# A change to a kernel

A Trainium2 kernel in Tile. Each change is traced through the code before it is run; then its result is given, and at the end why.

## The inputs

From the reference program:

~~~python
D_MODEL = 2048
BATCH = 1
SEQ = 256
DEPTH = 1
N_MEM = 256
HG_HEADS = 16
HG_KDIM = 128
HG_VDIM = 128
D_HG = HG_HEADS * HG_KDIM
D_HG_V = HG_HEADS * HG_VDIM
M2_HEADS = 32
M2_HEADDIM = 64
D_M2 = M2_HEADS * M2_HEADDIM
M2_GROUPS = 8
M2_DSTATE = 128
M2_CONV = 4
D_XBC = D_M2 + 2 * M2_GROUPS * M2_DSTATE
CHUNK = 64
XA_HEADS = 4
XA_HEADDIM = D_MODEL // XA_HEADS
D_FF = 5632
FFN_CONV = 3
NORM_EPS = 1e-6
M2_NORM_EPS = 1e-5
LB_FLOOR = 1e-30
IN_SPLITS = (D_HG, D_HG, D_HG_V, D_HG_V, D_M2, D_XBC, M2_HEADS, D_MODEL, D_MODEL)
N_IN = D_HG + D_HG + D_HG_V + D_HG_V + D_M2 + D_XBC + M2_HEADS + D_MODEL + D_MODEL
kernel_name = "hybrid_hgrn2_mamba2_gated_xattn_convglu"
_drawn_inputs = setup_inputs
def setup_inputs(seed: int = 0) -> dict:
    key = jax.random.key(seed)
    ks = jax.random.split(key, 32)
    L = DEPTH
    f32 = jnp.float32
    def nrm(k, shape, scale):
        return jax.random.normal(k, shape, f32) * scale
    dt0 = jnp.exp(jax.random.uniform(ks[8], (L, M2_HEADS), f32) * (math.log(0.1) - math.log(0.001))
                  + math.log(0.001))
    return {
        "x": nrm(ks[0], (BATCH, SEQ, D_MODEL), 1.0),
        "mem": nrm(ks[1], (BATCH, N_MEM, D_MODEL), 1.0),
        "mix_norm_g": 1.0 + nrm(ks[2], (L, D_MODEL), 0.02),
        "w_in": nrm(ks[3], (L, D_MODEL, N_IN), D_MODEL ** -0.5),
        "hg_lb_logits": 1.0 + nrm(ks[4], (L, D_HG), 0.3),
        "hg_norm_g": 1.0 + nrm(ks[5], (L, D_HG_V), 0.02),
        "m2_conv_w": nrm(ks[6], (L, M2_CONV, D_XBC), M2_CONV ** -0.5),
        "m2_conv_b": nrm(ks[7], (L, D_XBC), 0.02),
        "m2_dt_bias": dt0 + jnp.log(-jnp.expm1(-dt0)),
        "m2_A_log": jnp.log(jax.random.uniform(ks[9], (L, M2_HEADS), f32, 1.0, 16.0)),
        "m2_D": 1.0 + nrm(ks[10], (L, M2_HEADS), 0.1),
        "m2_norm_g": 1.0 + nrm(ks[11], (L, D_M2), 0.02),
        "w_branch_hg": nrm(ks[12], (L, D_HG_V, D_MODEL), D_HG_V ** -0.5),
        "w_branch_m2": nrm(ks[13], (L, D_M2, D_MODEL), D_M2 ** -0.5),
        "w_out": nrm(ks[14], (L, D_MODEL, D_MODEL), D_MODEL ** -0.5),
        "mem_norm_g": 1.0 + nrm(ks[15], (D_MODEL,), 0.02),
        "xa_norm_g": 1.0 + nrm(ks[16], (L, D_MODEL), 0.02),
        "xa_wq": nrm(ks[17], (L, D_MODEL, D_MODEL), D_MODEL ** -0.5),
        "xa_wkv": nrm(ks[18], (L, D_MODEL, 2 * D_MODEL), D_MODEL ** -0.5),
        "xa_wo": nrm(ks[19], (L, D_MODEL, D_MODEL), D_MODEL ** -0.5),
        "ffn_norm_g": 1.0 + nrm(ks[20], (L, D_MODEL), 0.02),
        "ffn_w_up": nrm(ks[21], (L, D_MODEL, 2 * D_FF), D_MODEL ** -0.5),
        "ffn_conv_w": nrm(ks[22], (L, FFN_CONV, D_FF), FFN_CONV ** -0.5),
        "ffn_conv_b": nrm(ks[23], (L, D_FF), 0.02),
        "ffn_w_down": nrm(ks[24], (L, D_FF, D_MODEL), D_FF ** -0.5),
        "final_norm_g": 1.0 + nrm(ks[25], (D_MODEL,), 0.02),
    }
def setup_inputs(seed=0):
    import zlib
    import numpy as np
    out = dict(_drawn_inputs(seed))
    spreads = {}
    factors = {'hg_norm_g': 5.746,
     'm2_conv_b': 4.096,
     'm2_norm_g': 6.069,
     'mem_norm_g': 8.0,
     'xa_norm_g': 8.0,
     'ffn_norm_g': 4.325,
     'ffn_conv_b': 6.233,
     'final_norm_g': 2.725}
    for name, (base, spread) in spreads.items():
        noise = np.random.default_rng([zlib.crc32(name.encode()), seed]).standard_normal(out[name].shape)
        drawn = base * np.exp(spread * noise) if base else spread * noise
        out[name] = __import__('jax').numpy.asarray(drawn.astype(out[name].dtype))
    for name, factor in factors.items():
        out[name] = (out[name] * factor).astype(out[name].dtype)
    return out
~~~

## The kernel

This version passes the check below. Parts that the changes do not touch are left out, as marked.

~~~python
from contextlib import ExitStack
import numpy as np
import concourse.bass as bass
import concourse.tile as tile
from concourse import mybir
from concourse._compat import with_exitstack
F32 = mybir.dt.float32
F32R = mybir.dt.float32r
I32 = mybir.dt.int32
U8 = mybir.dt.uint8
AF = mybir.ActivationFunctionType
ALU = mybir.AluOpType
AX = mybir.AxisListType
PSUM = bass.MemoryType.PSUM
DRAM = bass.MemoryType.DRAM
P = 128
T = 256
D = 2048
KD = D // P
FF = 5632
KF = FF // P
HEADS = 16
GROUPS = 8
EPS = 1e-6
M2_EPS = 1e-5
LN2 = 0.6931471805599453
LEVELS = (1, 2, 4, 8, 16, 32, 64)
PCOLS = {}
_off = 0
for _n, _w in (("mem_g", KD), ("mix_g", KD), ("xa_g", KD), ("ffn_g", KD),
               ("hg_g", KD), ("m2_g", KD), ("lb", KD), ("m2_cw", 128), ("m2_cb", 32),
               ("m2_d", KD), ("f_cw", KF * 3), ("f_cb", KF), ("dtb", 1), ("alog", 1)):
    PCOLS[_n] = (_off, _w)
    _off += _w
NPAR = _off
SMALL = 5
B = 32
NS = 6
FG = 10
NST = 7
def down_steps(half):
    rest = list(range(NST, KF // 2))
    if half:
        rest = rest[-4:] + rest[:-4]
    steps = []
    for s, ordinary in enumerate((3, 2, 1, 2, 1, 1, 1) if half else (2, 2, 2, 2, 2, 2, 1)):
        steps += [(False, rest.pop(0)) for _ in range(ordinary)] + [(True, s)]
    return steps + [(False, k) for k in rest]
MASKW = SMALL * B
CONSTW = P + T + P + B
@with_exitstack
def hybrid_trunk(ctx, tc, xT, memT, par, cst, msk, w_k0, w_ka, w_va, w_hg, w_hv, w_hog, w_ghg, w_bhg, w_dt,
                 w_z, w_m2, w_gm2, w_bm2, w_out, w_q, w_o, w_ug, w_uv, w_ut, w_dn, fin_g, outT):
    nc = tc.nc
    V, S, G, PE = nc.vector, nc.scalar, nc.gpsimd, nc.tensor
    cp = ctx.enter_context(tc.tile_pool(name="cp", bufs=1))
    dp = ctx.enter_context(tc.tile_pool(name="dp", bufs=1, space=DRAM))
    big = ctx.enter_context(tc.tile_pool(name="big", bufs=1))
    wp = ctx.enter_context(tc.tile_pool(name="wp", bufs=3))
    pj = ctx.enter_context(tc.tile_pool(name="pj", bufs=4, space=PSUM))
    pl = ctx.enter_context(tc.tile_pool(name="pl", bufs=2, space=PSUM))
    pm_ = ctx.enter_context(tc.tile_pool(name="pmisc", bufs=2, space=PSUM))
    pin = []
    def mm(*args, **kwargs):
        ins = PE.matmul(*args, **kwargs)
        if pin:
            tc.keep_in_program_order(ins)
    order = [w_ka[n] for n in range(KD - NS)]
    order += [w_hv[0, i] for i in range(4)] + [w_hog[0, i] for i in range(4)]
    for h in range(1, HEADS, 2):
        order += [w_hg[h - 1 + i // 2, i % 2] for i in range(4)]
        q = h // 4 + 1
        tok = w_ghg[h % 4 // 2] if q == HEADS // 4 else w_hog[q] if h % 4 == 1 else w_hv[q]
        order += [tok[i] for i in range(4)]
    order += [w_dt[0]] + [w_z[0, i] for i in range(4)] + [w_m2[0, i] for i in range(4)]
    for c in range(4):
        order += [w_ghg[c, i] for i in range(4) if c >= 2] + [w_bhg[c, i] for i in range(4)]
    for g in range(1, GROUPS):
        order += [w_z[g // 2, i] for i in range(4) if g % 2 == 0] + [w_m2[g, i] for i in range(4)]
    order += [w[c, i] for w in (w_gm2, w_bm2) for c in range(4) for i in range(4)]
    order += [w_out[n] for n in range(KD)]
    order += [w_q[n] for n in range(KD)]
    order += [w_va[g, i] for g in range(4) for i in range(4)]
    order += [w_o[n] for n in range(KD)]
    order += [w[p, i] for p in range(FG) for w in (w_uv, w_ug) for i in range(4)]
    order += [w_ut[c, i] for c in range(KF - 4 * FG) for i in range(2)]
    order += [w_dn[i, j] for i in range(2) for j in range(KF // 2)]
    sums = {len(order) - KF + KF // 2 * i + j for i in range(2)
            for j, (seven, _) in enumerate(down_steps(i)) if seven}
    AHEAD = 2
    WB = 5
    ready = []
    state = {"issued": 0, "used": 0}
    def halves(w, c, d, table=None):
        raw, cols, parts = w
        half = (cols // 256) * 128
        a, b = (0, half) if c < half else (half, cols)
        if c == a:
            hi = wp.tile([P, 1024], F32R, name="hi", bufs=WB)
            lo = wp.tile([P, 1024], F32R, name="lo", bufs=WB)
            parts.append((a, b, hi, lo))
        _, _, hi, lo = parts[-1]
        if table:
            with tc.tile_critical():
                nc.scalar.preload_act_table_set(table)
                S.copy(out=hi[:, c - a:d - a], in_=raw[:, c:d])
        else:
            S.copy(out=hi[:, c - a:d - a], in_=raw[:, c:d])
        V.tensor_tensor(out=lo[:, c - a:d - a], in0=raw[:, c:d],
                        in1=hi[:, c - a:d - a].bitcast(F32), op=ALU.subtract)
    def fetch(pool=wp, name="raw", bufs=3):
        src = order[state["issued"]]
        state["issued"] += 1
        w = (pool.tile([P, 2048], F32, name=name, bufs=bufs), src.shape[1], [])
        return src, w
    def issue():
        seven = state["issued"] in sums
        src, w = fetch()
        cols = w[1]
        nc.sync.dma_start(out=w[0][:, 0:cols], in_=src)
        if seven:
            ready.append(seven_forms(w[0]))
            return
        half = (cols // 256) * 128
        last = state["issued"] == len(order) - KF // 2 + 2
        halves(w, 0, half, "natural_log_exp_and_others" if last else None)
        halves(w, half, cols)
        ready.append(w[2])
    def seven_forms(raw):
        b11, b22, b12, b21 = [raw[:, 512 * i:512 * (i + 1)] for i in range(4)]
        forms = []
        def both(c, d):
            hi = wp.tile([P, 1024], F32R, name="hi", bufs=WB)
            lo = wp.tile([P, 1024], F32R, name="lo", bufs=WB)
            S.copy(out=hi[:, 0:d - c], in_=raw[:, c:d])
            V.tensor_tensor(out=lo[:, 0:d - c], in0=raw[:, c:d], in1=hi[:, 0:d - c].bitcast(F32),
                            op=ALU.subtract)
            forms.extend((hi[:, i:i + 512], lo[:, i:i + 512]) for i in range(0, d - c, 512))
# ... lines 139 to 148 left out
    def step():
        pin.append(True)
        for gen in list(background):
            if next(gen, False) is False:
                background.remove(gen)
        pin.pop()
    def drain():
        while background:
            step()
    def pause(n):
        for _ in range(n):
            yield True
    def prefetch(ahead):
        while state["issued"] < min(state["used"] + ahead, len(order)):
            issue()
    def weights():
        step()
        prefetch(1 + AHEAD)
        state["used"] += 1
        parts = ready.pop(0)
        return parts if state["used"] - 1 in sums else viewer(parts)
    def viewer(parts):
        def view(j, width):
            for a, b, hi, lo in parts:
                if a <= j * width < b:
                    o = j * width - a
                    return hi[:, o:o + width], lo[:, o:o + width]
        return view
    def hl_run(ps, parts, first, last, low_first=False):
        n = len(parts) - 1
        if low_first:
            for i, (_, wl, hl) in enumerate(parts):
                mm(ps[:, 0:T], lhsT=wl, rhs=hl[:, 0:T], start=first and i == 0, stop=False,
                   skip_group_check=True)
            for i, (wh, _, hl) in enumerate(parts):
                mm(ps, lhsT=wh, rhs=hl, start=False, stop=last and i == n, skip_group_check=True)
            return
        for i, (wh, _, hl) in enumerate(parts):
            mm(ps, lhsT=wh, rhs=hl, start=first and i == 0, stop=False)
        for i, (_, wl, hl) in enumerate(parts):
            mm(ps[:, 0:T], lhsT=wl, rhs=hl[:, 0:T], start=False, stop=last and i == n)
    def mm_run(ps, w, items, first, last, low_first=False):
        hl_run(ps, [(*w(j, P), hl) for j, hl in items], first, last, low_first)
    def project(hl):
        w = weights()
        ps = pj.tile([P, 512], F32, name="proj")
        mm_run(ps, w, [(k, hl[:, k, :]) for k in range(KD)], True, True, state["used"] % 2 == 0)
        return ps
    def project_tok(hl):
        ps = [pj.tile([P, 512], F32, name="proj") for _ in range(2)]
# ... lines 199 to 210 left out
    def join(pool, ps, out):
        tmp = pool.tile([P, T], F32, name="jt", bufs=2)
        S.copy(out=tmp, in_=ps[:, T:2 * T])
        V.tensor_tensor(out=out, in0=ps[:, 0:T], in1=tmp, op=ALU.add)
    def join_add(pool, ps, res, out):
        tmp = pool.tile([P, T], F32, name="jt", bufs=2)
        V.tensor_tensor(out=out, in0=ps[:, 0:T], in1=res, op=ALU.add)
        S.copy(out=tmp, in_=ps[:, T:2 * T])
        V.tensor_tensor(out=out, in0=out, in1=tmp, op=ALU.add)
    def split_scaled(dst, src, g):
        S.activation(out=dst[:, 0:T], in_=src, func=AF.Copy, scale=g)
        V.scalar_tensor_tensor(out=dst[:, T:2 * T], in0=src, scalar=g, in1=dst[:, 0:T].bitcast(F32),
                               op0=ALU.mult, op1=ALU.subtract)
    def split(dst, src):
        S.copy(out=dst[..., 0:T], in_=src)
        V.tensor_tensor(out=dst[..., T:2 * T], in0=src, in1=dst[..., 0:T].bitcast(F32), op=ALU.subtract)
    def rsqrt(out, ps, scale, eps_t):
        S.activation(out=out, in_=ps, func=AF.Ln, bias=eps_t, scale=scale)
        S.activation(out=out, in_=out, func=AF.Exp, scale=-0.5)
    def sumsq(pool, acc, src, first):
        if first:
            S.activation(out=acc, in_=src, func=AF.Square)
        else:
            sq = pool.tile([P, T], F32, name="sq", bufs=2)
            S.activation(out=sq, in_=src, func=AF.Square)
            V.tensor_tensor(out=acc, in0=acc, in1=sq, op=ALU.add)
    def row_rsqrt(pool, out, acc):
        ps = pm_.tile([P, 512], F32, name="misc")
        mm(ps[:, 0:T], lhsT=ones, rhs=acc, start=True, stop=True)
        rsqrt(out, ps[:, 0:T], 1.0 / D, eps_t)
    def col_rsqrt(out, acc):
        ps = pm_.tile([P, 512], F32, name="misc")
        for g in range(2):
            mm(ps[:, g:g + 1], lhsT=acc[:, g * P:(g + 1) * P], rhs=ones[:, 0:1],
                      start=True, stop=True)
        rsqrt(out, ps[:, 0:2], 1.0 / D, eps_t)
    def to_squares(yq, n, name):
        yd = dp.tile([n * B, T], F32, name=name, bufs=4)
        for b in range(P // B):
            G.dma_start(out=yd.rearrange("(n i) (b f) -> b i n f", i=B, b=P // B)[b],
                        in_=yq[b * B:(b + 1) * B, :].rearrange("i (n f) -> i n f", n=n))
        return yd
    def turned(pool, y, n, name):
        yq = pool.tile([P, 64 * n], F32, name="yq", bufs=2)
        V.transpose(out=yq, in_=y)
        return to_squares(yq, n, name)
    def in_order(x):
        return x.rearrange("p (b q t) -> p q b t", q=2, t=B)
    def split_in_order(dst, yc):
        hi, lo = [dst[:, o:o + T].rearrange("p (q b t) -> p q b t", q=2, t=B) for o in (0, T)]
        S.copy(out=hi, in_=in_order(yc))
        V.tensor_tensor(out=lo, in0=in_order(yc), in1=hi.bitcast(F32), op=ALU.subtract)
    s1 = big.tile([P, KD, 512], F32R, name="s1")
    s2 = big.tile([P, KD, 512], F32R, name="s2")
    par_t = cp.tile([P, NPAR], F32, name="par_t")
    cst_t = cp.tile([P, CONSTW], F32, name="cst_t")
    msk_t = cp.tile([P, MASKW], U8, name="msk_t")
    ones = cp.tile([P, P], F32, name="ones")
    both_eps = cp.tile([P, 2], F32, name="eps_t")
# ... lines 270 to 273 left out
    def pc(name, i=0, n=1):
        o, _ = PCOLS[name]
        return par_t[:, o + i:o + i + n]
# ... lines 277 to 280 left out
    kT_d = dp.tile([P, 8, T], F32, name="kT_d")
    h2_d = dp.tile([KD, P, T], F32, name="h2_d")
    rows_d = dp.tile([T, D], F32, name="rows_d")
    cum_d = dp.tile([32, T], F32, name="cum_d")
    r_mc = cp.tile([P, 2], F32, name="r_mc")
    with tc.tile_pool(name="st", bufs=1) as st:
        mraw = st.tile([P, KD, T], F32, name="mraw")
        xraw = big.tile([P, KD, T], F32, name="h")
        mski = st.tile([P, MASKW], I32, name="mski")
        macc = st.tile([P, T], F32, name="macc")
        xacc = st.tile([P, T], F32, name="xacc")
        r_mb = st.tile([P, T], F32, name="r_mb")
        r_xb = st.tile([P, T], F32, name="r_xb")
        nc.scalar.dma_start(out=par_t[:, 0:7 * KD], in_=par[:, 0:7 * KD])
        nc.scalar.preload_act_table_set("natural_log_exp_and_others")
        wps = pm_.tile([P, 512], F32, name="misc")
        for _ in range(8):
            mm(wps[:, 0:P], lhsT=ones, rhs=ones, start=True, stop=True)
        pss = [pj.tile([P, 512], F32, name="proj") for _ in range(4)] \
            + [pl.tile([P, 512], F32, name="lev") for _ in range(NS - 4)]
        W = NS * P
        def first_block(k, raw):
            split_scaled(s1[:, k, :], mraw[:, k, :], pc("mem_g", k))
            hi = wp.tile([P, 1024], F32R, name="hi", bufs=WB)
            lo = wp.tile([P, 1024], F32R, name="lo", bufs=WB)
            for c, d in ((0, W // 2), (W // 2, W)) if k < 2 else ((0, W),):
                S.copy(out=hi[:, c:d], in_=raw[:, c:d])
                V.tensor_tensor(out=lo[:, c:d], in0=raw[:, c:d], in1=hi[:, c:d].bitcast(F32),
                                op=ALU.subtract)
            sumsq(st, macc, mraw[:, k, :], k == 0)
            return hi, lo
        def column(n, k):
            c = slice(n * P, (n + 1) * P)
            return parts[k][0][:, c], parts[k][1][:, c], s1[:, k, :]
        parts = {}
        for kk in range(KD // 2):
            raw = st.tile([P, 2 * W], F32, name="raw0", bufs=4)
            if kk == 0:
                for k in range(2):
                    nc.sync.dma_start(out=mraw[:, k, :], in_=memT[:, k, :])
                    nc.sync.dma_start(out=raw[:, k * W:(k + 1) * W],
                                      in_=w_k0[kk, :, k * W:(k + 1) * W])
            else:
                nc.sync.dma_start(out=mraw[:, 2 * kk:2 * kk + 2, :], in_=memT[:, 2 * kk:2 * kk + 2, :])
                nc.sync.dma_start(out=raw, in_=w_k0[kk])
            for i in range(2):
                k = 2 * kk + i
                parts[k] = first_block(k, raw[:, i * W:(i + 1) * W])
                if k < KD - 4:
                    cols = [column(n, k) for n in range(NS)]
                    for n, (wh, _, hl) in enumerate(cols):
                        mm(pss[n], lhsT=wh, rhs=hl, start=k == 0, stop=False)
                    for n, (_, wl, hl) in enumerate(cols):
                        mm(pss[n][:, 0:T], lhsT=wl, rhs=hl[:, 0:T], start=False, stop=False)
        for n in range(NS):
            hl_run(pss[n], [column(n, k) for k in range(KD - 4, KD)], False, True)
        prefetch(AHEAD)
        def normed(r):
            for k in range(KD):
                u = st.tile([P, T], F32, name="u", bufs=2)
                V.scalar_tensor_tensor(out=u, in0=xraw[:, k, :], scalar=pc("mix_g", k),
                                       in1=r, op0=ALU.mult, op1=ALU.mult)
                split(s2[:, k, :], u)
                if k % 4 == 3 and k < KD - 1:
                    yield True
        keys = {}
        for n in range(KD):
            if n >= 8 and n % 4 == 0:
                y = st.tile([P, 1024], F32, name="raw0", bufs=4)
                for q, ps in enumerate(project_tok(s1)):
                    S.activation(out=y.rearrange("p (n q c) -> p q n c", q=2, c=B)[:, q],
                                 in_=ps.rearrange("p (n c) -> p n c", c=B), func=AF.Copy,
                                 scale=r_mc[:, q:q + 1])
                yq = st.tile([P, 1024], F32, name="raw0", bufs=4)
                V.transpose(out=yq, in_=y)
                keys[n // 4] = to_squares(yq, 16, "k_d")
            elif n < 8:
                ps = pss[n] if n < len(pss) else project(s1)
            if n == 0:
                row_rsqrt(st, r_mb, macc)
# ... lines 361 to 374 left out
            if n < 8:
                kt = st.tile([P, T], F32, name="kt", bufs=2)
# ... lines 377 to 380 left out
        lb = st.tile([P, 4, KD], F32, name="lb")
# ... lines 382 to 386 left out
        qsc = cp.tile([P, KD], F32, name="qsc")
# ... lines 388 to 392 left out
        lnl = cp.tile([P, KD], F32, name="lnl")
        nlnl = cp.tile([P, KD], F32, name="nlnl")
        V.tensor_scalar(out=lnl, in0=lb[:, 3], scalar1=-60.0 * LN2, scalar2=None, op0=ALU.add)
        V.tensor_scalar(out=nlnl, in0=lnl, scalar1=-1.0, scalar2=None, op0=ALU.mult)
    pm = big.tile([P, 2, D], F32, name="h")
    mx = ctx.enter_context(ExitStack())
    mp = mx.enter_context(tc.tile_pool(name="mp", bufs=1))
    ab = [mp.tile([P, 3 * P], F32, name=f"a{i}") for i in range(2)]
    for a in ab:
        G.memset(a, 0.0)
    def softplus_neg_abs(x, w, absolute=False):
        if not absolute:
            S.activation(out=w, in_=x, func=AF.Abs)
            x = w
        S.activation(out=w, in_=x, func=AF.Exp, scale=-1.0)
        S.activation(out=w, in_=w, func=AF.Ln, bias=1.0)
    def free(t, off, dims):
        return bass.AP(t.tensor, t.offset + off, [list(t.ap[0])] + [list(d) for d in dims])
    def hg_values():
        ps = project_tok(s2)
        v = mp.tile([P, 2, 512], F32, name="vc", bufs=2)
        for g in range(2):
            S.copy(out=v[:, g, :], in_=ps[g])
        return v
    def hg_gates():
        ps = project_tok(s2)
        w = mp.tile([P, 2, 512], F32, name="sz", bufs=2)
        sg = mp.tile([P, 2, 512], F32, name="sg", bufs=2)
        for g in range(2):
            S.activation(out=w[:, g, :], in_=ps[g], func=AF.Abs)
            S.activation(out=sg[:, g, :], in_=ps[g], func=AF.Relu, scale=-1.0)
        softplus_neg_abs(w, w, absolute=True)
        V.tensor_tensor(out=sg, in0=sg, in1=w, op=ALU.add)
        S.activation(out=sg, in_=sg, func=AF.Exp, scale=-1.0)
        return sg
    def hg_project(h):
        ps = project(s2)
        kq = mp.tile([P, 2, T], F32, name="kq", bufs=2)
        tmp = mp.tile([P, T], F32, name="jt", bufs=2)
        S.activation(out=tmp, in_=ps[:, T:2 * T], func=AF.Copy, scale=qsc[:, h:h + 1])
        V.scalar_tensor_tensor(out=kq[:, 1, :], in0=ps[:, 0:T], scalar=qsc[:, h:h + 1], in1=tmp,
                               op0=ALU.mult, op1=ALU.add)
        ps = project(s2)
        zz = mp.tile([P, 1, T], F32, name="sz", bufs=2)
        join(mp, ps, zz[:, 0, :])
        return kq, zz
    def split_turned(dst, yc, g):
        y = mp.tile([P, T], F32, name="jt", bufs=2)
        S.activation(out=y.rearrange("p (g b t) -> p g b t", b=P // B, g=2),
                     in_=yc.rearrange("p (b g t) -> p g b t", b=P // B, g=2), func=AF.Copy, scale=g)
        split(dst, y)
    def hg_scan(h, kq, zz, v, sg):
        hv = slice((h % 4) * P, (h % 4 + 1) * P)
        yield from pause(2 * (h % 2))
        w = mp.tile([P, 2, T], F32, name="w", bufs=1)
# ... lines 448 to 450 left out
        lf = mp.tile([P, T], F32, name="lf", bufs=1)
# ... lines 452 to 455 left out
        bb = mp.tile([P, 2, T], F32, name="bb", bufs=1)
# ... lines 457 to 459 left out
        t = mp.tile([P, T], F32, name="t", bufs=1)
# ... lines 461 to 463 left out
        ql = mp.tile([P, T // B, B + B // 2], F32, name="ql", bufs=1)
# ... lines 465 to 467 left out
        e = [mp.tile([P, 3, T], F32, name=f"e{j}", bufs=1) for j in range(2)]
        lev = {hw: e[i // 3][:, i % 3, :] for i, hw in enumerate(LEVELS[1:])}
        for j in range(2):
            for hw in LEVELS[1 + 3 * j:4 + 3 * j]:
# ... lines 472 to 477 left out
        ec = mp.tile([P, T], F32, name="ec", bufs=1)
# ... lines 479 to 491 left out
        lp = pl.tile([P, 512], F32, name="lev")
        ep = pl.tile([P, 512], F32, name="lev")
# ... lines 494 to 507 left out
        for g in range(2):
            for blk in range(P // B):
                t0 = g * P + blk * B
                mm(lp[blk * B:(blk + 1) * B, g * W1:(g + 1) * W1], lhsT=kq[:, 0, t0:t0 + B],
                          rhs=ql[:, t0 // B, :], start=True, stop=True)
            for i, hw in enumerate(LEVELS[1:SMALL]):
                o = 2 * W1 + (2 * i + g) * B
                for blk in range(P // B):
# ... lines 516 to 519 left out
        sm = mp.tile([P, 2, B], F32, name="sm", bufs=1)
# ... lines 521 to 539 left out
        ps = pm_.tile([P, 512], F32, name="misc")
# ... lines 541 to 543 left out
        y = mp.tile([P, T], F32, name="lf", bufs=1)
# ... lines 545 to 548 left out
        r = mp.tile([P, 4], F32, name="rt", bufs=2)
# ... lines 550 to 555 left out
        yc = mp.tile([P, T], F32, name="yc", bufs=2)
# ... lines 557 to 559 left out
    yh = big.tile([P, KD, 512], F32R, name="s1")
    vs, sgs = [hg_values()], [hg_gates()]
    for h in range(HEADS):
        background.append(hg_scan(h, *hg_project(h), vs[h // 4], sgs[h // 4]))
        if h % 2 and h // 4 + 1 == HEADS // 4:
            c = h % 4 // 2
            for g, ps in enumerate(project_tok(s2)):
                S.copy(out=pm[:, g, c * 512:(c + 1) * 512], in_=ps)
        elif h % 4 == 1:
# ... lines 569 to 571 left out
    dt_tok = mp.tile([P, 2, 32, 2], F32, name="dt_tok", bufs=1)
    cum_tok = mp.tile([P, 2, 32], F32, name="cum_tok", bufs=1)
    def m2_dt():
        ps = project(s2)
        rows = mp.tile([P, 2, T], F32, name="bb", bufs=1)
        raw, cum = rows[:, 0, :], rows[:, 1, :]
# ... lines 578 to 580 left out
        w = mp.tile([P, T], F32, name="lf", bufs=1)
# ... lines 582 to 584 left out
        an = mp.tile([P, 1], F32, name="an", bufs=1)
# ... lines 586 to 588 left out
        one = mp.tile([P, T], F32, name="jt", bufs=2)
        V.memset(one[0:32], 1.0)
        V.tensor_tensor_scan(out=cum[0:32], data0=one[0:32], data1=w[0:32], initial=0.0,
                             op0=ALU.mult, op1=ALU.add)
        nc.sync.dma_start(out=cum_d, in_=cum[0:32])
        background.append(m2_dt_rows(raw, cum))
    def m2_dt_rows(raw, cum):
        yield from pause(2)
        ps = pm_.tile([P, 512], F32, name="misc")
        for g in range(2):
            for o, x in ((0, raw), (64, cum)):
                ins = PE.transpose(ps[:, o + 32 * g:o + 32 * g + 32], x[0:32, g * P:(g + 1) * P],
                                   eye[0:32, 0:32])
                tc.keep_in_program_order(ins)
        V.tensor_copy(out=dt_tok, in_=free(ps, 0, [(32, 2), (1, 32), (0, 2)]))
        V.tensor_copy(out=cum_tok, in_=ps[:, 64:128].rearrange("p (g h) -> p g h", g=2))
    def m2_chunk(g, i):
        return 2 * g + i if i < 2 else (16 + g if i == 2 else 24 + g)
    def m2_gates():
        zt = mp.tile([P, 2, 512], F32, name="sg", bufs=2)
        for q, ps in enumerate(project_tok(s2)):
            S.copy(out=zt[:, q, :], in_=ps)
        return zt
    def m2_project(g):
        sz = mp.tile([P, 4, T], F32, name="sz", bufs=2)
        cb = mp.tile([P, 4, T], F32, name="vc", bufs=2)
        nc.sync.dma_start(out=cb, in_=cum_d[4 * g:4 * g + 4, :].partition_broadcast(P))
        for i in range(4):
            c = m2_chunk(g, i)
            ps = project(s2)
            raw = mp.tile([P, T], F32, name="t", bufs=1)
            join(mp, ps, raw)
# ... lines 621 to 628 left out
    def m2_scan(g, sz, cb, zt):
        yield from pause(1 + 2 * (g % 2) if g else 0)
        xc = mp.tile([P, 2 * T], F32, name=("w", "ql")[g % 2], bufs=1)
        xv = xc.rearrange("p (m i t) -> p i m t", i=2, t=B)
# ... lines 633 to 642 left out
        x = mp.tile([P, 2, T], F32, name="kq", bufs=2)
        G.dma_start(out=x, in_=yd.rearrange("(q p) c -> p q c", p=P))
        yield from pause(2)
        lm = [mp.tile([P, 2, 3 * P], F32, name=f"e{j}", bufs=1) for j in range(2)]
# ... lines 647 to 657 left out
        ps = pm_.tile([P, 512], F32, name="misc")
# ... lines 659 to 668 left out
        xd = mp.tile([P, 2, T], F32, name="bb", bufs=1)
# ... lines 670 to 674 left out
        yp = pm_.tile([P, 512], F32, name="misc")
# ... lines 676 to 682 left out
        y = mp.tile([P, 2 * T], F32, name="kq", bufs=2)
# ... lines 684 to 689 left out
        yt = mp.tile([P, 2, T], F32, name="bb", bufs=1)
        G.dma_start(out=yt, in_=yd.rearrange("(q p) c -> p q c", p=P))
        yield from pause(4 if g + 1 < GROUPS else 3)
        y = mp.tile([P, 2 * T], F32, name="kq", bufs=2)
        r = mp.tile([P, 4], F32, name="rt", bufs=2)
# ... lines 695 to 708 left out
        yc = mp.tile([P, 2, T], F32, name="yc", bufs=2)
        G.dma_start(out=yc, in_=yd.rearrange("(i p) t -> p i t", p=P))
        yield from pause(4 if g + 1 < GROUPS else 3)
        for i in range(2):
            dst, gn = ym[:, 2 * g + i, :], pc("m2_g", 2 * g + i)
# ... lines 714 to 721 left out
    def gate(name="sz"):
        ps = project_tok(s2)
        sg = mp.tile([P, 2, 512], F32, name=name, bufs=2)
        for g in range(2):
            S.activation(out=sg[:, g, :], in_=ps[g], func=AF.Sigmoid)
        return sg
# ... lines 728 to 730 left out
    for c in range(4):
        o = pm[:, :, c * 512:(c + 1) * 512]
        if c < 2:
            sg = o
            tc.keep_in_program_order(S.activation(out=o, in_=o, func=AF.Sigmoid))
        else:
            sg = gate()
        if c == 3:
# ... lines 739 to 742 left out
    ym = big.tile([P, KD, 512], F32R, name="s1")
# ... lines 744 to 747 left out
    def turn(c):
        for j in range(2):
            tp = pl.tile([P, 512], F32, name="lev")
            for i in range(2):
                for g in range(2):
                    n = 4 * c + 2 * j + i
                    ins = PE.transpose(tp[:, i * T + g * P:i * T + (g + 1) * P],
                                       pm[:, g, n * P:(n + 1) * P], eye)
                    tc.keep_in_program_order(ins)
            split(mg[:, 4 * c + 2 * j:4 * c + 2 * j + 2, :], tp.rearrange("p (n t) -> p n t", n=2))
    def turn_later(c, steps):
        yield from pause(steps)
        turn(c)
    def turn_off(c, y):
        ycs = []
        for j in range(2):
            yd = turned(mp, y[:, 2 * T * j:2 * T * (j + 1)], T // B, "x_d")
            yc = mp.tile([P, 2, T], F32, name="yc", bufs=2)
            G.dma_start(out=yc, in_=yd.rearrange("(i p) t -> p i t", p=P))
            ycs.append(yc)
        yield from pause(3)
        for j in range(2):
            for i in range(2):
                split_in_order(mg[:, 4 * c + 2 * j + i, :], ycs[j][:, i, :])
    sgs = [gate("sg" if c >= 2 else "sz") for c in range(4)]
    mg = big.tile([P, KD, 512], F32R, name="s2")
    for c in range(4):
        ps = project_tok(ym)
        sg = sgs[c]
        y = mp.tile([P, 4 * T], F32, name="vc", bufs=2)
        for g in range(2):
            V.tensor_tensor(out=sg[:, g, :], in0=ps[g], in1=sg[:, g, :], op=ALU.mult)
            o = pm[:, g, c * 512:(c + 1) * 512]
            if c == 3:
                V.tensor_tensor(out=o, in0=o, in1=sg[:, g, :], op=ALU.add)
            else:
                V.tensor_tensor(out=y.rearrange("p (n q c) -> p q n c", q=2, c=B)[:, g],
                                in0=o.rearrange("p (n c) -> p n c", c=B),
# ... lines 786 to 792 left out
    ap = xp.enter_context(tc.tile_pool(name="ap", bufs=1))
    h1 = big.tile([P, KD, T], F32, name="h")
    u2 = big.tile([P, KD, 512], F32R, name="s1")
    acc = ap.tile([P, T], F32, name="acc", bufs=1)
    pss = [pj.tile([P, 512], F32, name="proj") for _ in range(4)]
# ... lines 798 to 803 left out
    for n in range(KD):
        if n % 2 == 0:
            xr = ap.tile([P, 2, T], F32, name="xr", bufs=2)
            nc.sync.dma_start(out=xr, in_=xT[:, n:n + 2, :])
        ps = pss[n] if n < 4 else project(mg)
        join_add(ap, ps, xr[:, n % 2, :], h1[:, n, :])
        split_scaled(u2[:, n, :], h1[:, n, :], pc("xa_g", n))
        sumsq(ap, acc, h1[:, n, :], n == 0)
    r_qc = ap.tile([P, 2], F32, name="r_qc")
    col_rsqrt(r_qc, acc)
    qs_c = ap.tile([P, 2], F32, name="qs_c")
    V.tensor_scalar(out=qs_c, in0=r_qc, scalar1=512.0 ** -0.5, scalar2=None, op0=ALU.mult)
    m2s = big.tile([P, KD, 512], F32R, name="s2")
    pTs, pcs = [], []
    def attend(h, qT, kT):
        yield True
        y = ap.tile([P, 2 * T], F32, name="py", bufs=1)
        yv = y.rearrange("p (n q c) -> p q n c", q=2, c=B)
        for g in range(2):
            ps = pm_.tile([P, 512], F32, name="misc")
            hl_run(ps, [(qT[:, c, g * P:(g + 1) * P], qT[:, c, T + g * P:T + (g + 1) * P],
                         kT[:, c, :]) for c in range(4)], True, True)
            pr = ap.tile([P, T], F32, name="pr", bufs=2)
            join(ap, ps, pr)
            mxv = ap.tile([P, 4], F32, name="mxv", bufs=2)
# ... lines 829 to 837 left out
        yc = ap.tile([P, 2, T], F32, name="pc", bufs=4)
        G.dma_start(out=yc, in_=yd.rearrange("(m p) t -> p m t", p=P))
        pcs.append(yc)
    def weights_of(h):
        pT = pTs[0][:, h % 2 * 2:h % 2 * 2 + 2, :]
        for m in range(2):
            split_in_order(pT[:, m, :], pcs[h][:, m, :])
        pTs.append(pT)
    def first_weights():
        yield from pause(2)
        pTs.append(ap.tile([P, 4, 512], F32R, name="qT", bufs=1))
        weights_of(0)
    def weigh(h, v):
        for c in range(4):
            cs = slice(c * P, (c + 1) * P)
            ps = pm_.tile([P, 512], F32, name="misc")
            hl_run(ps, [(v[:, 2 * m, cs], v[:, 2 * m + 1, cs], pTs[h + 1][:, m, :]) for m in range(2)],
                   True, True)
            o = ap.tile([P, T], F32, name="o", bufs=2)
# ... lines 857 to 862 left out
    for h in range(4):
        kr = ap.tile([P, 4, T], F32, name="kr", bufs=1)
        kT = ap.tile([P, 4, 512], F32R, name="kH", bufs=2)
        if h < 2:
            nc.sync.dma_start(out=kr, in_=kT_d[:, 4 * h:4 * h + 4, :])
            S.copy(out=kT[:, :, 0:T], in_=kr)
            V.tensor_tensor(out=kT[:, :, T:2 * T], in0=kr, in1=kT[:, :, 0:T].bitcast(F32),
                            op=ALU.subtract)
        else:
            nc.sync.dma_start(out=kr, in_=keys[h].rearrange("(c p) t -> p c t", p=P))
            for c in range(4):
                split_in_order(kT[:, c, :], kr[:, c, :])
        qT = ap.tile([P, 4, 512], F32R, name="qT", bufs=1)
        for c in range(4):
            k = 4 * h + c
            if c % 2 == 0:
                mr = ap.tile([P, 2, T], F32, name="xr", bufs=2)
                nc.sync.dma_start(out=mr, in_=memT[:, k:k + 2, :])
            ps = project(u2)
            q = ap.tile([P, T], F32, name="o", bufs=2)
# ... lines 883 to 886 left out
    oh = big.tile([P, KD, 512], F32R, name="s1")
    background.append(first_weights())
    for h in range(4):
        ps = project_tok(m2s)
        v = ap.tile([P, 4, 512], F32R, name="kH", bufs=2)
# ... lines 892 to 898 left out
    u3 = big.tile([P, KD, 512], F32R, name="s2")
    acc = ap.tile([P, T], F32, name="acc", bufs=1)
    def residual(n):
        ht = ap.tile([P, T], F32, name="o", bufs=2)
        V.transpose(out=ht, in_=h1[:, n, :])
        nc.sync.dma_start(out=h2_d[n], in_=ht)
        split_scaled(u3[:, n, :], h1[:, n, :], pc("ffn_g", n))
        sumsq(ap, acc, h1[:, n, :], n == 0)
    def added(p, yc):
        yield from pause(4)
        for i in range(4):
            hv = h1[:, 4 * p + i, :].rearrange("p (q b t) -> p q b t", q=2, t=B)
            V.tensor_tensor(out=hv, in0=in_order(yc[:, i, :]), in1=hv, op=ALU.add)
            residual(4 * p + i)
            yield True
    for p in range(2):
        yq = ap.tile([P, 1024], F32, name="kr", bufs=1)
        for q, ps in enumerate(project_tok(oh)):
            V.transpose(out=yq.rearrange("p (n q r) -> p q n r", q=2, r=B)[:, q],
                        in_=ps.rearrange("p (n c) -> p n c", c=B))
        yd = to_squares(yq, 16, "o_d")
        yc = ap.tile([P, 4, T], F32, name="kH", bufs=2)
# ... lines 921 to 927 left out
    r_f = cp.tile([P, T], F32, name="r_f")
    row_rsqrt(ap, r_f, acc)
    xp.close()
    fp = ctx.enter_context(tc.tile_pool(name="fp", bufs=1))
    ha = fp.tile([P, KF - 24, 512], F32R, name="ha")
    hb = big.tile([P, 8, 512], F32R, name="h")
    hc = big.tile([P, KD, 512], F32R, name="s1")
    hid = [ha[:, i, :] for i in range(KF - 24)] + [hc[:, i, :] for i in range(KD)] \
        + [hb[:, i, :] for i in range(8)]
    fx = ctx.enter_context(ExitStack())
    fu = fx.enter_context(tc.tile_pool(name="fu", bufs=1))
    h2_sq = h2_d.rearrange("n (b i) t -> i (n b) t", i=B)
    def rows_out(name):
        yq = fu.tile([P, 1024], F32, name="yq", bufs=1)
        for q, ps in enumerate(project_tok(u3)):
            V.transpose(out=yq.rearrange("p (n q r) -> p q n r", q=2, r=B)[:, q],
                        in_=ps.rearrange("p (n c) -> p n c", c=B))
        return to_squares(yq, 16, name)
    def token_order(x):
        return x.rearrange("p (q b t) -> p q b t", q=2, t=B)
    def gated(c, g):
        gc = fu.tile([P, T], F32, name="gc", bufs=2)
        S.activation(out=gc, in_=g, func=AF.Identity, bias=pc("f_cb", c), scale=pc("f_cw", 3 * c + 2))
        for s in range(1, 3):
            V.scalar_tensor_tensor(out=gc[:, s:T], in0=g[:, 0:T - s],
                                   scalar=pc("f_cw", 3 * c + 2 - s), in1=gc[:, s:T],
                                   op0=ALU.mult, op1=ALU.add)
        S.activation(out=gc, in_=gc, func=AF.Gelu)
        V.tensor_tensor(out=gc, in0=gc, in1=r_f, op=ALU.mult)
        return gc
    def four(p, vd, gd):
        yield True
        vts, gts = [], []
        for j in range(2):
            for name, d, ts in (("gt", gd, gts), ("vt", vd, vts)):
                t = fu.tile([P, 2, T], F32, name=name, bufs=2)
                G.dma_start(out=t, in_=d[j * T:(j + 1) * T, :].rearrange("(i p) t -> p i t", p=P))
                ts.append(t)
        yield from pause(3)
        for i in range(4):
            c = 4 * p + i
            g = fu.tile([P, T], F32, name="g", bufs=1)
            V.tensor_tensor(out=token_order(g), in0=in_order(gts[i // 2][:, i % 2, :]),
                            in1=token_order(r_f), op=ALU.mult)
            gc = gated(c, g)
            V.tensor_tensor(out=token_order(gc), in0=token_order(gc),
                            in1=in_order(vts[i // 2][:, i % 2, :]), op=ALU.mult)
            split(hid[c], gc)
            if i < 3:
                yield True
    def residual_rows(i):
        if 2 <= i < 18:
            b, n = (i - 2) // 2, i % 2 * (D // 2)
            nc.scalar.dma_start(
                out=rows_d[b * B:(b + 1) * B, n:n + D // 2].rearrange("i (n c) -> i n c", c=B),
                in_=h2_sq[:, n // B:n // B + D // 2 // B, b * B:(b + 1) * B])
    for p in range(FG):
        residual_rows(2 * p)
        vd = rows_out("v_d")
        residual_rows(2 * p + 1)
        background.append(four(p, vd, rows_out("g_d")))
    for c in range(4 * FG, KF):
        ps = project(u3)
        g = fu.tile([P, T], F32, name="g", bufs=1)
        join(fu, ps, g)
        V.tensor_tensor(out=g, in0=g, in1=r_f, op=ALU.mult)
        gc = gated(c, g)
        ps = project(u3)
        up = fu.tile([P, T], F32, name="yq", bufs=1)
        join(fu, ps, up)
        V.tensor_tensor(out=gc, in0=gc, in1=up, op=ALU.mult)
        split(hid[c], gc)
    drain()
    fx.close()
    fd = ctx.enter_context(tc.tile_pool(name="fd", bufs=1))
    xs = big.tile([P, NST, 3, 256], F32R, name="s2")
    def inputs(k, g):
        return hid[k][:, g * P:(g + 1) * P], hid[k][:, T + g * P:T + (g + 1) * P]
    def input_forms(s):
        k = 2 * s
        tmp = fd.tile([P, 4, 512], F32, name="c")
        a, d = ha[:, k:k + 2, 0:T], ha[:, k:k + 2, T:2 * T]
        V.tensor_tensor(out=tmp[:, 0:2, 0:T], in0=a.bitcast(F32), in1=d.bitcast(F32), op=ALU.add)
        a11, a21, a12, a22 = [tmp[:, i, j * P:(j + 1) * P] for i in range(2) for j in range(2)]
        y1, x2, x4, y3 = [tmp[:, 2, j * P:(j + 1) * P] for j in range(4)]
        for out, p, q in ((y1, a21, a22), (x2, a11, y1), (x4, a12, x2), (y3, a21, a11)):
            V.tensor_tensor(out=out, in0=p, in1=q, op=ALU.subtract)
        three = tmp[:, 2, 0:3 * P].rearrange("p (j t) -> p j t", j=3)
        S.copy(out=xs[:, s, :, 0:P], in_=three)
        V.tensor_tensor(out=xs[:, s, :, P:2 * P], in0=three, in1=xs[:, s, :, 0:P].bitcast(F32),
                        op=ALU.subtract)
        S.copy(out=ha[:, k, P:T], in_=y3)
        V.tensor_tensor(out=ha[:, k, T + P:2 * T], in0=y3, in1=ha[:, k, P:T].bitcast(F32),
                        op=ALU.subtract)
    def mm_tok(ps, x, w, start=False, stop=False):
        mm(ps, lhsT=x[0], rhs=w[0], start=start, stop=False)
        mm(ps, lhsT=x[0], rhs=w[1], start=False, stop=False)
        mm(ps, lhsT=x[1], rhs=w[0], start=False, stop=stop)
    def last_sums(b, c0, c1):
        return own[c0 // T][:, 0:T] if b == 3 else acc[b]
    rows = outT.rearrange("(g p) c -> p g c", p=P)
    ss = fd.tile([P, 2, 5], F32, name="ss")
    for i in range(2):
        steps = down_steps(i)
        acc = [pj.tile([P, 512], F32, name="proj") for _ in range(4)]
        own = [pl.tile([P, 512], F32, name="lev") for _ in range(2)] \
            + [pm_.tile([P, 512], F32, name="misc") for _ in range(2)]
        if i:
            acc, own = own, acc
        for j, (seven, q) in enumerate(steps):
            if i == 1 and 4 <= j < 8:
                o = first[:, j - 4, :]
                V.tensor_tensor(out=o, in0=o, in1=gr[:, j % 2 * 512:j % 2 * 512 + 512], op=ALU.mult)
            if j == 10 * i:
                gr = fd.tile([P, 1024], F32, name="gr")
                nc.sync.dma_start(out=gr, in_=fin_g[i:i + 1, :].partition_broadcast(P))
            last = i == 1 and j >= len(steps) - 2
            if i == 0:
                for s in range(NST):
                    if j == 3 * s:
                        input_forms(s)
            w = weights()
            if last and j < len(steps) - 1:
                held = w, q
            elif last:
                V.tensor_tensor(out=c[:, 3, :], in0=acc[3], in1=c[:, 3, :], op=ALU.add)
                for b, c0, c1 in ((0, 0, 512), (1, 0, 512), (2, 0, 512), (3, 0, 256), (3, 256, 512)):
                    ps = last_sums(b, c0, c1)
                    for x, p in (held, (w, q)):
                        for k in range(2):
                            wh, wl = x(2 * k + b % 2, 512)
                            mm_tok(ps, inputs(2 * p + k, b // 2), (wh[:, c0:c1], wl[:, c0:c1]),
                                   start=b == 3 and p == held[1] and k == 0, stop=p == q and k == 1)
            elif seven:
                y1, x2, x4 = [(xs[:, q, n, 0:P], xs[:, q, n, P:2 * P]) for n in range(3)]
                a11, y3 = inputs(2 * q, 0), inputs(2 * q, 1)
                a12, a22 = inputs(2 * q + 1, 0), inputs(2 * q + 1, 1)
                one = dict(start=q == 0, stop=q == NST - 1)
                mm_tok(own[0], a11, w[0], **one)
                mm_tok(acc[1], x4, w[1])
                mm_tok(own[3], y3, w[2], **one)
                mm_tok(acc[0], a12, w[3])
                mm_tok(own[2], x2, w[4], **one)
                mm_tok(own[1], y1, w[5], **one)
                mm_tok(acc[2], a22, w[6])
            else:
                for k in range(2):
                    for b in range(4):
                        mm_tok(acc[b], inputs(2 * q + k, b // 2), w(2 * k + b % 2, 512),
                               start=j == 0 and k == 0,
                               stop=j == len(steps) - (3 if i == 1 and b == 3 else 1) and k == 1)
            if seven and q == NST - 1:
                c = fd.tile([P, 4, 512], F32, name="c") if i == 0 else \
                    big.tile([P, 4, 512], F32, name="h")
                S.copy(out=c[:, 0, :], in_=own[0])
                V.tensor_tensor(out=c[:, 2, :], in0=own[2], in1=c[:, 0, :], op=ALU.subtract)
                V.tensor_tensor(out=c[:, 1, :], in0=own[1], in1=c[:, 2, :], op=ALU.add)
                V.tensor_tensor(out=c[:, 2, :], in0=own[3], in1=c[:, 2, :], op=ALU.add)
                V.tensor_tensor(out=c[:, 3, :], in0=own[1], in1=c[:, 2, :], op=ALU.add)
                for b in range(4):
                    hr = fd.tile([P, 512], F32, name="hr", bufs=2)
                    o = 1024 * i + b % 2 * 512
                    nc.sync.dma_start(out=hr, in_=rows_d[b // 2 * P:(b // 2 + 1) * P, o:o + 512])
                    V.tensor_tensor(out=c[:, b, :], in0=c[:, b, :], in1=hr,
                                    op=ALU.subtract if b == 2 else ALU.add)
        if i == 0:
            for b in range(4):
                g, n = b // 2, b % 2
                V.tensor_tensor(out=c[:, b, :], in0=acc[b], in1=c[:, b, :],
                                op=ALU.subtract if b == 2 else ALU.add)
                S.activation(out=acc[b], in_=c[:, b, :], func=AF.Square,
                             accum_out=ss[:, g, n:n + 1])
            first = c
    def then(ins):
        tc.keep_in_program_order(ins)
    two = wp.tile([P, 4, 512], F32, name="raw", bufs=3)
    for b, c0, c1, slot in ((0, 0, 512, 2), (1, 0, 512, 3), (2, 0, 512, 2), (3, 0, 256, 3),
                            (3, 256, 512, 4)):
        g, n = b // 2, b % 2
        o = c[:, b, c0:c1]
        ps = last_sums(b, c0, c1)
        then(V.tensor_tensor(out=o, in0=ps, in1=o, op=ALU.subtract if b == 2 else ALU.add))
        then(S.activation(out=ps, in_=o, func=AF.Square, accum_out=ss[:, g, slot:slot + 1]))
        then(V.tensor_tensor(out=two[:, b, c0:c1], in0=o, in1=gr[:, n * 512 + c0:n * 512 + c1],
                             op=ALU.mult))
        if slot == 3 and g == 0 or slot == 3 and c1 == T:
            r = fd.tile([P, 3], F32, name="r", bufs=2)
            then(V.tensor_reduce(out=r[:, 0:1], in_=ss[:, g, 0:3 + g], axis=AX.X, op=ALU.add))
            then(V.tensor_scalar(out=r[:, 1:2], in0=r[:, 0:1], scalar1=1.0 / D, scalar2=EPS,
                                 op0=ALU.mult, op1=ALU.add))
        if n == 1 and (g == 0 or slot == 4):
            s = r[:, 2:3]
            then(S.activation(out=s, in_=ss[:, g, slot:slot + 1], func=AF.Ln, bias=r[:, 1:2],
                              scale=1.0 / D))
            then(S.activation(out=s, in_=s, func=AF.Exp, scale=-0.5))
            one = first[:, 2 * g:2 * g + 2, :]
            x, y = two[:, 2 * g, :], two[:, 2 * g + 1, :]
            if g == 0:
                then(S.activation(out=one, in_=one, func=AF.Copy, scale=s))
                then(V.tensor_scalar(out=two[:, 0:2, :], in0=two[:, 0:2, :], scalar1=s, scalar2=None,
                                     op0=ALU.mult))
            else:
                then(V.tensor_scalar(out=y, in0=y, scalar1=s, scalar2=None, op0=ALU.mult))
                then(S.activation(out=x, in_=x, func=AF.Copy, scale=s))
                then(V.tensor_scalar(out=one, in0=one, scalar1=s, scalar2=None, op0=ALU.mult))
            nc.sync.dma_start(out=rows[:, g, 1536:2048], in_=y)
            (nc.scalar if g else nc.sync).dma_start(out=rows[:, g, 1024:1536], in_=x)
            nc.sync.dma_start(out=rows[:, g, 0:1024].rearrange("p (n c) -> p n c", n=2), in_=one)
def _cols(w):
    k, n = w.shape
    return np.ascontiguousarray(
        w.reshape(k // P, P, n // P, P).transpose(2, 1, 0, 3)).reshape(n // P, P, k)
def _toks(w):
    k, n = w.shape
    return np.ascontiguousarray(
        w.reshape(4, k // (4 * P), P, n // 512, 512).transpose(3, 0, 2, 1, 4)
    ).reshape(n // 512, 4, P, 2048)
def _vec(v):
    return np.asarray(v).reshape(-1, P).T
def _tokens(x):
    return np.ascontiguousarray(np.asarray(x).reshape(T, KD, P).transpose(2, 1, 0))
def _layout(inp):
# ... lines 1150 to 1153 left out
    swap = np.arange(D).reshape(GROUPS, 2, P // B, B).transpose(0, 2, 1, 3).ravel()
    xs = _cols(cut(10240, 2048)).reshape(GROUPS, 2, P, 2048)
    b = _cols(cut(12288, 1024))[:, None]
    c = _cols(cut(13312, 1024))[:, None]
# ... lines 1158 to 1164 left out
    out[:4] = out[:4].reshape(2, 2, P, 2, 1024).transpose(3, 0, 2, 1, 4).reshape(4, P, 2048)
    dn = inp["ffn_w_down"][0].reshape(KF // 2, 2, P, 2, 2, 512).transpose(3, 0, 1, 4, 2, 5)
    dn = np.stack([np.stack([dn[i, q][[0, 1, 0, 1], [0, 1, 1, 0]] if seven else
                             dn[i, q].reshape(4, P, 512) for seven, q in down_steps(i)])
                   for i in range(2)])
    par = np.zeros((P, NPAR), f)
    def put(name, a):
        o, w = PCOLS[name]
        par[:a.shape[0], o:o + w] = a
# ... lines 1174 to 1182 left out
    put("m2_d", _vec(np.repeat(inp["m2_D"][0], 64)))
    put("f_cw", inp["ffn_conv_w"][0].T.reshape(KF, P, 3).transpose(1, 0, 2).reshape(P, KF * 3))
    put("f_cb", _vec(inp["ffn_conv_b"][0]))
    put("dtb", inp["m2_dt_bias"][0].reshape(32, 1))
# ... lines 1187 to 1194 left out
    cst[:, P + T + P:] = np.tile(np.eye(B, dtype=f), (P // B, 1))
# ... lines 1196 to 1198 left out
    return {
# ... lines 1200 to 1202 left out
        "w_bhg": _toks(inp["w_branch_hg"][0]), "w_dt": _cols(dt),
        "w_z": _toks(cut(8192, 2048)[:, swap]), "w_m2": np.concatenate([xs, b, c], 1), "w_gm2": _toks(cut(16416, 2048)),
        "w_bm2": _toks(inp["w_branch_m2"][0]), "w_out": out,
        "w_q": _cols(inp["xa_wq"][0]), "w_o": np.concatenate([_toks(inp["xa_wo"][0][:, :1024]).reshape(8, P, D), _cols(inp["xa_wo"][0][:, 1024:])]),
        "w_ug": _toks(up[:, :up_to]), "w_uv": _toks(up[:, FF:FF + up_to]),
        "w_ut": np.stack([_cols(up[:, up_to:FF]), _cols(up[:, FF + up_to:])], 1),
        "w_dn": np.ascontiguousarray(dn.transpose(0, 1, 3, 2, 4)).reshape(2, KF // 2, P, 2048),
        "fin_g": np.asarray(inp["final_norm_g"], f).reshape(2, 1024),
    }
def kernel(**inputs):
# ... lines 1213 to 1217 left out
    for name, a in arrays.items():
        feed[f"in_{name}"] = np.ascontiguousarray(a)
        args.append(nc.dram_tensor(f"in_{name}", a.shape, mybir.dt.from_np(a.dtype),
                                   kind="ExternalInput").ap())
    out = nc.dram_tensor("out", (T, D), F32, kind="ExternalOutput").ap()
# ... lines 1223 to 1227 left out
~~~

## The check

Each version is built for the chip and then run in the instruction-level simulator with its race detector on. The run must end, and the outputs must be finite and agree with the reference within bounds. A version can fail by a data race, a semaphore race, a deadlock, NaN or inf, wrong values, a read of memory that it has not written, or a refusal by the build. The simulator fills memory that was never written with NaN and refuses most reads of bytes that still belong to an earlier tile. Tile gives a tile its slot at its first write; tiles of one tag take their slots in the order in which the code first writes them, while other ready work may be reordered; a deadlock over slots is found when the kernel is built.

## Change 1, to the kernel above

~~~diff
--- before.py
+++ after.py
@@ -37,13 +37,13 @@
 B = 32
 NS = 6
 FG = 10
-NST = 7
+NST = 7, 9
 def down_steps(half):
-    rest = list(range(NST, KF // 2))
+    rest = list(range(NST[half], KF // 2))
     if half:
         rest = rest[-4:] + rest[:-4]
     steps = []
-    for s, ordinary in enumerate((3, 2, 1, 2, 1, 1, 1) if half else (2, 2, 2, 2, 2, 2, 1)):
+    for s, ordinary in enumerate((3, 1, 1, 1, 1, 1, 1, 0, 0) if half else (2, 2, 2, 2, 2, 2, 1)):
         steps += [(False, rest.pop(0)) for _ in range(ordinary)] + [(True, s)]
     return steps + [(False, k) for k in rest]
 MASKW = SMALL * B
@@ -1000,7 +1000,7 @@
     drain()
     fx.close()
     fd = ctx.enter_context(tc.tile_pool(name="fd", bufs=1))
-    xs = big.tile([P, NST, 3, 256], F32R, name="s2")
+    xs = big.tile([P, NST[1], 3, 256], F32R, name="s2")
     def inputs(k, g):
         return hid[k][:, g * P:(g + 1) * P], hid[k][:, T + g * P:T + (g + 1) * P]
     def input_forms(s):
@@ -1043,8 +1043,8 @@
                 nc.sync.dma_start(out=gr, in_=fin_g[i:i + 1, :].partition_broadcast(P))
             last = i == 1 and j >= len(steps) - 2
             if i == 0:
-                for s in range(NST):
-                    if j == 3 * s:
+                for s in range(NST[1]):
+                    if j == (3 * s if s < NST[0] else 3 * s - 4):
                         input_forms(s)
             w = weights()
             if last and j < len(steps) - 1:
@@ -1062,7 +1062,7 @@
                 y1, x2, x4 = [(xs[:, q, n, 0:P], xs[:, q, n, P:2 * P]) for n in range(3)]
                 a11, y3 = inputs(2 * q, 0), inputs(2 * q, 1)
                 a12, a22 = inputs(2 * q + 1, 0), inputs(2 * q + 1, 1)
-                one = dict(start=q == 0, stop=q == NST - 1)
+                one = dict(start=q == 0, stop=q == NST[i] - 1)
                 mm_tok(own[0], a11, w[0], **one)
                 mm_tok(acc[1], x4, w[1])
                 mm_tok(own[3], y3, w[2], **one)
@@ -1076,7 +1076,7 @@
                         mm_tok(acc[b], inputs(2 * q + k, b // 2), w(2 * k + b % 2, 512),
                                start=j == 0 and k == 0,
                                stop=j == len(steps) - (3 if i == 1 and b == 3 else 1) and k == 1)
-            if seven and q == NST - 1:
+            if seven and q == NST[i] - 1:
                 c = fd.tile([P, 4, 512], F32, name="c") if i == 0 else \
                     big.tile([P, 4, 512], F32, name="h")
                 S.copy(out=c[:, 0, :], in_=own[0])
~~~

### Trace

1. The hunks, in order.
 - `NST = 7` becomes `NST = 7, 9`. `down_steps` starts `rest` at `NST[half]`, and half 1's ordinary counts become `(3, 1, 1, 1, 1, 1, 1, 0, 0)`. This alters `order`/`sums`, the step lists and the `w_dn` packing.
 - `xs`, tag "s2" in `big`, grows from 7 to 9 entries.
 - The `input_forms` loop runs s = 0..8, at `j == 3 * s` for s < 7 and at `3 * s - 4` for s = 7, 8. It touches `ha`, `xs` and the `fd` tag "c".
 - `stop=q == NST[i] - 1` sets the last matmul of the `own` banks.
 - `if seven and q == NST[i] - 1` decides when `c` is created: tag "c" of `fd` in half 0, tag "h" of `big` in half 1.

2. Step lists. KF = 44, so KF // 2 = 22.
 - Half 0: `rest` = 7..21 (15 entries), counts (2,2,2,2,2,2,1) = 13. Ordinary q7 is at j = 0, q8 at j = 1, seven s0 at j = 2. Then s1 at 5, s2 at 8, s3 at 11, s4 at 14, s5 at 17. One ordinary at 18, s6 at 19, then q20 and q21 at j = 20 and 21. Total 22.
 - Half 1: `rest` = 9..21 (13 entries), rotated to 18,19,20,21,9,...,17. Counts sum to 9. Ordinary at j = 0,1,2 (q18,19,20), s0 at 3, q21 at 4, s1 at 5, then alternating up to s6 at 15, s7 at 16, s8 at 17. Ordinary q14..17 follow at j = 18..21. Total 22.
 - Both halves keep 22 steps, so `order`, the shape of `w_dn` and `np.stack` still agree. `sums` and the `dn` packing both call `down_steps(i)`, so each packed block has the kind its step expects.

3. Space and indices of `xs`. One entry is 3 × 256 × 4 = 3072 bytes, so nine take 27648 bytes. Tag "s2" is already sized by `[P, KD, 512]`, 16 × 512 × 4 = 32768 bytes. The tile fits its slot. `input_forms(8)` reads `ha[:, 16:18]`, and `ha` has KF - 24 = 20 rows. Closed.

4. Does `input_forms(7)` or `(8)` spoil an operand that half 0 still needs? It overwrites `ha[:, k, P:T]` and `ha[:, k, T + P:2 * T]` for k = 14 and 16 with y3. Half 0 uses hid[14..17] as ordinary inputs at q7 and q8, which are j = 0 and j = 1. The forms are traced at j = 17 and j = 20, and Tile orders these writes behind the earlier matmul reads. Half 1 has no ordinary q7 or q8 because `rest` starts at 9. Values are right here.

5. Accumulation flags. In half 0 `start` is at q = 0 and `stop` at q = 6, the last seven step. In half 1 `stop` is at q = 8, j = 17. `acc` banks start at j = 0, ordinary in both halves. In half 1 the bank for b = 3 stops at `len(steps) - 3` = 19, an ordinary step (q15), before the held pair at 20 and 21. Consistent.

6. Half 1's `c` from `big`, tag "h", needs `hb` released. `hb` is hid[36..43], q18..21, used at j = 0,1,2,4 in half 1. `c` is first written at j = 17. No later step reads `hb`. Closed.

7. The consecutive seven steps at j = 15, 16, 17 put more pressure on "hi"/"lo", which have WB = 5 slots. `seven_forms` is partly left out, so its tile count per block is not counted here and no finding rests on it.

8. Now tag "c" of `fd`. The pool is `tile_pool(name="fd", bufs=1)`, and both `tmp = fd.tile([P, 4, 512], F32, name="c")` in `input_forms` and half 0's `c = fd.tile([P, 4, 512], F32, name="c")` carry that name. So they share one slot, and that slot is given in the order of first writes.
 - j = 0: tmp of s0 is written, read into `xs` and `ha`, and freed. j = 3, 6, 9, 12, 15 do the same for s1..s5.
 - j = 17: 3 × 7 - 4 = 17, tmp of s7. j = 18: 3 × 6 = 18, tmp of s6. The order 7 before 6 is harmless, since each writes its own `xs` entry, and s6 is consumed at j = 19.
 - j = 19: seven with q = 6 = `NST[0] - 1`. `c` takes the slot with `S.copy(out=c[:, 0, :], in_=own[0])`.
 - j = 20: 3 × 8 - 4 = 20, `input_forms(8)` asks for a new tmp of tag "c". Its first write is `V.tensor_tensor(out=tmp[:, 0:2, 0:T], ...)`, which comes after `c`'s first write in code order.

9. Is `c` free by then? After the half, `V.tensor_tensor(out=c[:, b, :], in0=acc[b], ...)` writes it, then `first = c` keeps it. Half 1 multiplies `first[:, j - 4, :]` by `gr` at j = 4..7, and the tail scales and stores `one = first[:, 2 * g:2 * g + 2, :]` to `rows`. So the release of `c` follows the final stores. Before the change the last `input_forms` call was s6 at j = 18, ahead of `c`; the new call is behind it.

10. Can the tail finish without tmp of s8? Half 1's seven step at j = 17 reads `xs[:, 8, ...]` and y3 in `ha[:, 16, P:T]`, both produced from that tmp. Its matmuls close the `own` groups, which feed half 1's `c`, then `ss`, then the scale `s` applied to `one`. So the last accesses of `first` wait on `xs[8]`, `xs[8]` waits on tmp, and tmp waits for the slot that `first` holds. The ring closes on every schedule. Taking the slots in the other order is not available, since tiles of one tag are first written in code order, and `bufs=1` gives no second slot.

11. Weighing. Indices, `xs` space, step counts, flags and the "h" reuse all hold. The certain fault is the single "c" slot: `input_forms(8)` at j = 20 comes one step after half 0's result took the slot until the end of the kernel. The slot cycle should be found when the kernel is built, before any value is computed. The forecast is a deadlock.

Verdict before the run: it deadlocks (chance of passing: 3 in 100).

### Result

The version deadlocked.

~~~text
DeadlockException: Deadlock detected!
Tile c_19361 (needed by I-19362, InstTensorTensor from kernel.py::1010) is waiting for a slot of tag 'c' (without tag= or offset=, a tile's tag is its name) of pool 'fd' (bufs=1); all of that tag's slots are held by c_19343.
Tile hr_20169 (needed by I-20170, InstDMACopy from kernel.py::1090) is waiting for a slot of tag 'hr' (without tag= or offset=, a tile's tag is its name) of pool 'fd' (bufs=2); all of that tag's slots are held by hr_20163, hr_20166.
Tile hi_20128 (needed by I-20130, InstTensorCopy from kernel.py::108) is waiting for a slot of tag 'hi' (without tag= or offset=, a tile's tag is its name) of pool 'wp' (bufs=5); all of that tag's slots are held by hi_20055, hi_20059, hi_20066, hi_20097, hi_20101.
If the tiles on a line above must be live at the same time, raise bufs= for their tag or give some of them another tag.
  line 1223, in kernel: with tile.TileContext(nc) as tc:
~~~

## Trying a fix

Step 8 found it: c_19343 is half 0's result, written at j = 19, and c_19361 is the tmp of `input_forms(8)` at j = 20, line 1010. The `hr` and `hi` lines are waits downstream. The repair forms s = 8 before j = 19.

~~~diff
--- before.py
+++ after.py
@@ -1045,5 +1045,5 @@
             if i == 0:
                 for s in range(NST[1]):
-                    if j == (3 * s if s < NST[0] else 3 * s - 4):
+                    if j == (3 * s if s < NST[0] else 3 * s - 7):
                         input_forms(s)
             w = weights()
~~~

Now s = 7 falls at j = 14 and s = 8 at j = 17, so every tmp precedes the result in tag "c", and no tile is added. Half 0 reads q7 and q8 at j = 0 and 1, before y3 overwrites them. The risks left are the adjacent seven steps, whose slots wait only on earlier matmuls, and rounding in two more seven-product blocks. Both look small. Chance of passing: 88 in 100.

The patched version passed the check.

The patch cures the fault for the check, which now passes; the patched version was not run on a chip. It changes only where s = 7 and s = 8 are formed, so the nine seven steps of half 1 stay. The try's "wait only on earlier matmuls" is false: `in1=hi[:, 0:d - c].bitcast(F32)` makes a vector read hold the `hi` slot too. Its trust in adjacent seven steps rested partly on left-out lines.

## Why change 1 failed

The rule comes from the page's own statement on slots and from the code: with `bufs=1`, tiles of one tag take the single slot in code order of first write. A scratch tile placed behind a long-lived tile can be written only after that tile's release, so the release must not depend on the scratch tile's result.

The kernel before the change was protected because its last `input_forms` call, s = 6 at j = 18, came ahead of half 0's result.

On a chip. The build stops while the instructions are being ordered, so no program exists and nothing reaches a chip.

The trace in hindsight. Steps 8 to 10 decided it. Step 1 is false where it says that the change alters `order`: its entries stay `w_dn[i, j]` over the same 22 steps of each half, and only `sums`, the step lists and the packing of `w_dn` change. Step 7 left a doubt about the partly left-out `seven_forms` and drew no finding; the patched version keeps the three consecutive seven steps at j = 15, 16 and 17 and passes, so that doubt is settled for the check. No second fault showed.

To carry over. When a call that allocates a scratch tile is added or rescheduled, list every tile of its tag in code order and check, for a one-slot tag, that no long-lived tile is first written before the last scratch tile whose result that long-lived tile's release depends on. With more slots, the same fault needs such tiles to hold all of them.
